# A change to a kernel

A Trainium2 kernel in raw Bass. Each change is traced through the code before it is run; then its result is given, and at the end why.

## The inputs

From the reference program:

~~~python
D_MODEL = 1024
BATCH = 1
SEQ = 512
DEPTH = 1
DEC_BATCH = 8
DEC_SEQ = 4
PAST_LEN = 4096
PAGE_SIZE = 128
MLA_HEADS = 8
QK_NOPE = 64
QK_ROPE = 32
V_HEAD = 64
Q_LORA = 256
KV_LORA = 128
FOX_HEADS = 8
FOX_HEAD_DIM = 64
FOX_W = FOX_HEADS * FOX_HEAD_DIM
MIX_WIDTH = MLA_HEADS * V_HEAD + FOX_W
IN_SIZES = (Q_LORA, KV_LORA, QK_ROPE, FOX_W, FOX_W, FOX_W, FOX_HEADS)
N_IN = sum(IN_SIZES)
IN_SPLITS = tuple(int(v) for v in np.cumsum(IN_SIZES)[:-1])
N_GROUPS = 4
EXPERTS_PER_GROUP = 8
TOP_K = 2
D_EXPERT = 256
Q_BLOCK = 128
ROPE_THETA = 10000.0
EPS = 1e-6
NEG = -1e30
MLA_SCALE = (QK_NOPE + QK_ROPE) ** -0.5
FOX_SCALE = FOX_HEAD_DIM ** -0.5
kernel_name = "hymba_mla_fox_hier_moe_step"
~~~

The reference program's inputs, by name, type and shape:

~~~text
x_prompt: float32 [1, 512, 1024]
x_sample: float32 [8, 4, 1024]
cache_mla_latent: float32 [320, 1, 128, 128]
cache_mla_krope: float32 [320, 1, 128, 32]
cache_fox_k: float32 [320, 1, 128, 8, 64]
cache_fox_v: float32 [320, 1, 128, 8, 64]
cache_fox_logf: float32 [320, 1, 128, 8]
page_table: int32 [8, 32]
c_prompt: float32 [1, 1024]
c_sample: float32 [8, 1024]
w_ada: float32 [1, 1024, 6144]
b_ada: float32 [1, 6144]
g_pre_mix: float32 [1, 1024]
g_post_mix: float32 [1, 1024]
g_pre_ffn: float32 [1, 1024]
g_post_ffn: float32 [1, 1024]
w_in: float32 [1, 1024, 1960]
b_forget: float32 [1, 8]
g_q_lora: float32 [1, 256]
g_kv_lora: float32 [1, 128]
w_uq: float32 [1, 256, 8, 96]
w_uk: float32 [1, 8, 128, 64]
w_uv: float32 [1, 8, 128, 64]
w_o: float32 [1, 1024, 1024]
w_group_router: float32 [1, 1024, 4]
b_group_router: float32 [1, 4]
w_expert_router: float32 [1, 1024, 4, 8]
b_expert_router: float32 [1, 4, 8]
w_gate: float32 [1, 4, 8, 1024, 256]
w_up: float32 [1, 4, 8, 1024, 256]
w_down: float32 [1, 4, 8, 256, 1024]
~~~

## The kernel

This version passes the check below. Parts that the changes do not touch are left out, as marked.

~~~python
from contextlib import ExitStack
import numpy as np
import concourse.bass as bass
from concourse import mybir
F32 = mybir.dt.float32
I32 = mybir.dt.int32
U32 = mybir.dt.uint32
ALU = mybir.AluOpType
ACT = mybir.ActivationFunctionType
AX = mybir.AxisListType
P = 128
D = 1024
KD = D // P
SEQ, NB, NS = 512, 8, 4
RS = NB * NS
PT = SEQ // P
NT = PT + 1
TOK = SEQ + RS
H = 8
QL, KL, R, NOPE, VH, FD = 256, 128, 32, 64, 64, 64
# ... lines 21 to 27 left out
EXP = NG * NE
CAP = 96
SIDE = CAP // 32
GW, DW = 2 * F * SIDE // 4, D * SIDE // 4
OB = 128
KB = 1 - (CAP - TOK) // OB
OVER = 2 * TOK // (CAP + 1)
SLOTS = EXP * CAP + OVER * OB
EMPTY = 8192.0
# ... lines 37 to 43 left out
QD = D // 4
def side_by_side(tab):
    at, where, parts = 0, {}, []
    for name, a in tab.items():
        where[name] = (at, a.shape[1])
        at += a.shape[1]
        parts.append(a.astype(np.float32))
    return np.concatenate(parts, axis=1), where
def constants():
    p = np.arange(P)
    tab = {}
    tab["ident"] = np.eye(P)
    tab["causal"] = np.where(p[None, :] <= p[:, None], 0.0, NEG)
    tab["later"] = p[:, None] > p[None, :]
    tab["negtri"] = -1.0 * np.concatenate([p[:, None] <= p[None, :], np.ones((P, SEQ - P))], axis=1)
    j, h = p // H, p % H
    tab["same_later"] = (h[:, None] == h[None, :]) & (j[:, None] > j[None, :])
    tab["same"] = h[:, None] == h[None, :]
    g, hh = p // HQ, (p % HQ) // NS
    tab["spread"] = np.concatenate(
        [(j[:, None] == CJ * c + g[None, :]) & (h[:, None] == hh[None, :]) for c in range(4)], axis=1)
    tab["mod32"] = (p[:, None] % HQ) == (p[None, :] % HQ)
    half = R // 2
    inv = np.power(np.float32(10000.0), (-np.arange(half, dtype=np.float32) / np.float32(half)))
    pos = np.zeros((P, NT), np.float32)
    pos[:, :PT] = (np.arange(SEQ).reshape(PT, P)).T
    pos[:, PT] = PAST + p % NS
    ang = pos[:, :, None] * inv[None, None, :]
    tab["cos"] = np.cos(ang).reshape(P, -1)
    tab["sin"] = np.sin(ang).reshape(P, -1)
    m = np.zeros((P, RS))
    r = np.arange(RS)
    m[:RS] = -1.0 * ((r[:, None] // NS == r[None, :] // NS) & (r[:, None] <= r[None, :]))
    tab["negtri_new"] = m
    m = np.zeros((P, HQ))
    m[:H] = np.arange(H)[:, None] == np.arange(HQ)[None, :] // NS
    tab["spread_new"] = m
    m = np.zeros((P, 2 * NS))
    m[:HQ] = np.tile(np.where(np.arange(NS)[None, :] <= (np.arange(HQ) % NS)[:, None], 0.0, NEG), (1, 2))
    tab["mask_new"] = m
    m = np.zeros((P, P))
    m[0] = 1
    tab["sel_prompt"] = m
    m = np.zeros((P, RS))
    m[1:1 + NB] = np.arange(NB)[:, None] == r[None, :] // NS
    tab["sel_sample"] = m
    tab["quarter"] = (p % QPP)[:, None]
    tab["first8"] = np.tile(8.0 - np.arange(8), (P, 1))
    return side_by_side(tab)
def moe_constants():
# ... lines 94 to 99 stand in the diff
    tab["empty"] = np.full((P, SLOTS // P), EMPTY)
    return side_by_side(tab)
class Units:
    def __init__(self, names):
        self.at = {n: i for i, n in enumerate(names)}
        self.per = [(len(names) + 1) // 2, len(names) // 2]
    def bank(self, name):
        return self.at[name] % 2
    def before(self, name, b):
        i = self.at[name]
# ... lines 110 to 115 left out
def layer(nc, a, o, cst, where, h2_rows, slot_rows, y_rows, cst2, where2):
    U = Units(LOOP_UNITS)
    with ExitStack() as ctx:
        ps = ctx.enter_context(nc.psum_tensor("ps", [P, 4096], F32))
# ... lines 120 to 123 left out
        def sb(n, at=None):
            r, off = at or (region(n), 0)
            return r[:, off:off + n]
        def plus(at, n):
            return at[0], at[1] + n
        def split(v, **k):
            (key, n), = k.items()
            return v.rearrange(f"p (a {key}) -> p a {key}", **k)
        s = {}
        def sem(name):
            if name not in s:
                s[name] = ctx.enter_context(nc.semaphore(name))
            return s[name]
        def bank(i, n=512):
            return ps[:, 512 * i:512 * i + n]
        ctab = sb(cst.shape[1])
        C = {k: ctab[:, at:at + n] for k, (at, n) in where.items()}
        ident = C["ident"]
        X0 = (region(NT * D), 0)
        x = split(sb(NT * D, X0), b=D)
        HT0 = (region(KD * TOK), 0)
        hT = split(sb(KD * TOK, HT0), b=TOK)
        G = sb(2 * D)
# ... lines 147 to 150 left out
        QA0 = (region(H * TOK), 0)
        qabsT = split(sb(H * TOK, QA0), b=TOK)
        ckvT = sb(TOK)
# ... lines 154 to 171 left out
        SCR = (region(52900 - used[0]), 0)
        ring = [split(sb(4096, plus(SCR, 4096 * i)), b=512) for i in range(3)]
        R2 = plus(SCR, 3 * 4096)
        ring.append(split(sb(4096, X0), b=512))
# ... lines 176 to 178 left out
        HOME = [0, 1, 2, 0, 1, 2, 0, 3, 1, 2, 0, 3, 1, 2, 0, 3]
        USE = LOADS[:13] + LOADS[14:] + [LOADS[13]]
        ada_banks = (2, 4, 5)
        xn = [sb(D, plus(R2, 6144)), sb(D, plus(R2, 7168))]
        zc = split(sb(NT * CIN, R2), b=CIN)
        cqT = split(sb(2 * TOK, plus(R2, 2120)), b=TOK)
# ... lines 185 to 192 left out
        c9 = sb(D, R2)
        cs9 = sb(D, plus(R2, D))
# ... lines 195 to 198 left out
        kTs = split(sb(2 * CJ * 512, HT0), b=512)
        lfT = sb(256, plus(HT0, 4096))
        mixn = split(sb(PT * D, X0), b=D)
# ... lines 202 to 239 left out
        wo = split(sb(KD * D, SCR), b=D)
        gb = sb(D, plus(SCR, 8192))
        gbs = sb(D, plus(SCR, 9216))
        yt = [sb(D, plus(SCR, 10240)), sb(D, plus(SCR, 11264))]
        xn2 = [sb(D, plus(SCR, 12288)), sb(D, plus(SCR, 13312))]
# ... lines 245 to 250 left out
        wgu = [split(sb(KD * 2 * F, at), b=2 * F) for at in (ZF0, QA0, SCR, plus(SCR, 6144))]
        wdn = [split(sb(2 * D, at), b=D) for at in (plus(ZF0, 4096), EW, plus(SCR, 4096), plus(SCR, 10240))]
        hg = [sb(D, plus(EW, 2048)), sb(D, plus(EW, 3072))]
        gu_s, act_s = sb(GW, plus(EW, 4096)), split(sb(2 * CAP, plus(EW, 4480)), b=CAP)
        actT = split(sb(2 * CAP, plus(EW, 4672)), b=CAP)
        hgT = split(sb(KD * CAP, HT0), b=CAP)
        ysb = [sb(D, plus(HT0, D)), sb(D, plus(HT0, 2 * D))]
        pair = [[sb(D, plus(SCR, D * (2 * t + j)) if t < PT else plus(ZF0, D * j)) for j in range(2)] for t in range(NT)]
        ysum = [sb(D, plus(ZF0, 4 * D)), sb(D, plus(ZF0, 5 * D))]
        qflat = qr.rearrange("p t n -> p (t n)")
        pick = [split(qflat[:, 160 * j:160 * j + 160], b=EXP) for j in range(2)]
# ... lines 262 to 267 stand in the diff
        placei = split(krT4[:, 20:20 + 2 * NT], b=NT).bitcast(U32)
        wsel = split(krT4[:, 40:40 + 2 * NT], b=NT)
        over = krT4[:, 64:64 + P]
        overT, rank, osel = krT4[:, 304:304 + P], krT4[:, 193:194], krT4[:, 280:280 + OVER]
        ybase = krT4[:, 432:432 + EXP]
        olistf = krT4[:, 204:204 + OVER + 1]
        olisti = krT4[:, 224:224 + OVER + 1].bitcast(I32)
        ocolf, otokf = krT4[0:CAP, 250:251], krT4[0:CAP, 251:252]
        opairi, otoki = krT4[0:CAP, 252:253].bitcast(U32), krT4[0:CAP, 253:254].bitcast(U32)
        KIND_F, KIND_M = 0, 1
        block = ctx.enter_context(nc.Block())
        rows = [P] * PT + [RS]
        names = ["g_pre_mix", "g_post_mix", "g_pre_ffn", "g_post_ffn"]
        def zdst(i, t):
            r = rows[t]
            return zc[0:r, t, :] if i == 0 else zf[0:r, t, (i - 1) * 512:i * 512]
        @block.sync
        def _(sp):
# ... lines 286 to 294 left out
            for n in range(16):
                r = HOME[n]
                held = [i for i in range(n) if HOME[i] == r]
                if held:
                    sp.wait_ge(sem("ring_used"), USE.index(LOADS[held[-1]]) + 1)
# ... lines 300 to 311 left out
                if n == 2:
                    sp.wait_ge(sem("tables"), 2)
                    b_ada = a["b_ada"].rearrange("l (b g i) -> l b g i", g=4, i=512)
                    for g in range(4):
                        sp.dma_start(modadd[32 * g:32 * g + 9, :, :], b_ada[:, :, g, :].broadcast_to([9, 3, 512])).then_inc(sem("g_in"), 16)
                    for nme, b, g0 in zip(names, (0, 1, 2, 2), (2, 0, 0, 2)):
                        for h in range(2):
                            g = g0 + h
                            sp.dma_start(modmul[32 * g:32 * g + 9, b, :], a[nme][:, h * 512:(h + 1) * 512].broadcast_to([9, 512])).then_inc(sem("g_in"), 16)
                if n == 3:
                    for ap, nme in ((gq, "g_q_lora"), (gkv, "g_kv_lora"), (bfg, "b_forget"), (brt[:, 0:NG], "b_group_router")):
                        sp.dma_start(ap, a[nme].broadcast_to([P, ap.shape[1]])).then_inc(sem("vec_in"), 16)
                    sp.dma_start(brt[:, NG:36], a["b_expert_router"].rearrange("l g e -> l (g e)").broadcast_to([P, 32])).then_inc(sem("vec_in"), 16)
# ... lines 325 to 342 left out
            for b in range(NB):
                sp.wait_ge(sem("pv_done0"), b)
                sp.wait_ge(sem("pv_done1"), b)
                sp.dma_start(vnew[0:NS, :], o["s_fv"][bass.ds(b, 1), 0].rearrange("b s h d -> (b s) (h d)")).then_inc(sem("new_in"), 16)
                sp.dma_start(cnew[0:NS, :], o["s_ckv"][bass.ds(b, 1), 0].rearrange("b s n -> (b s) n")).then_inc(sem("new_in"), 16)
# ... lines 348 to 352 left out
            sp.dma_start(moe_tab, cst2).then_inc(sem("const2_in"), 16)
            sp.wait_ge(sem("const2_in"), 16)
            sp.dma_start(slot_rows.rearrange("(p n) o -> p (n o)", p=P), C2["empty"]).then_inc(sem("const2_in"), 16)
# ... lines 356 to 365 left out
            def load_expert(e, q, done, parts=3):
                for src, dst in ((wg, wgu[q][:, :, 0:F]), (wu, wgu[q][:, :, F:2 * F]), (wd, wdn[q][:, :, :]))[:parts]:
                    sp.dma_start(dst, src[bass.ds(e, 1)].rearrange("e p k f -> (e p) k f")).then_inc(done, 16)
            for q in range(2):
                load_expert(q, q, sem(f"ew_in{q}"))
            for t in range(NT):
                sp.wait_ge(sem("h2_a"), t + 1)
                sp.dma_start(h2_rows[t * P:t * P + rows[t], :], h2r[t][0:rows[t], :]).then_inc(sem(f"h2_out{t % 2}"), 16)
            sp.wait_ge(sem("x1_done"), NT)
            load_expert(2, 2, sem("ew_in2"))
            sp.wait_ge(sem("h2_out0"), 48)
            sp.wait_ge(sem("h2_out1"), 32)
            load_expert(3, 3, sem("ew_in3"))
            with sp.Fori(1, EXP // 4) as i:
                for q in range(4):
                    sp.wait_ge(sem("gu"), 4 * i + q - 3)
                    load_expert(4 * i + q, q, sem(f"ew_in{q}"), parts=2)
# ... lines 383 to 388 stand in the diff
                        sp.wait_ge(sem("down"), EXP + 2 * m)
                    e = sp.value_load(olisti[0:1, m:m + 1], min_val=0, max_val=EXP - 1)
                    load_expert(e, 0, sem("ew_in0"))
                    for half in range(2):
                        n = 2 * m + half
                        if n:
                            sp.wait_ge(sem("y_over"), 16 * n)
                        at = EXP * CAP + OB * m + half * (OB - CAP)
                        sp.dma_start(ocolf, slot_rows[at:at + CAP, :], allow_slow_non_contiguous=True).then_inc(sem("ocol_in"), 16)
                sp.drain()
            sp.wait_ge(sem("olist"), 2)
            for t in range(NT):
                if t >= 3:
                    sp.wait_ge(sem(f"pair_in{t % 3}"), 32)
                for j in range(2):
                    sp.dma_start(pair[t][j][0:rows[t], :], y_rows[j * TOK + t * P:j * TOK + t * P + rows[t], :]).then_inc(sem(f"pair_in{t % 3}"), 16)
            for t in range(NT):
                sp.wait_ge(sem("y_done"), t + 1)
                dst = o["y_prompt"][0, t * P:(t + 1) * P, :] if t < PT else o["y_sample"].rearrange("b s n -> (b s) n")
                sp.dma_start(dst, x[0:rows[t], t, :]).then_inc(sem("y_out"), 16)
            sp.wait_ge(sem("y_out"), 16 * NT)
        @block.gpsimd
        def _(pool):
# ... lines 412 to 423 left out
            pool.tensor_scalar(basef, basef, float(QPP), C["quarter"], ALU.mult, ALU.add).then_inc(sem("idx"), 1)
# ... lines 425 to 428 left out
            for c in range(NC):
                pool.tensor_scalar(c_idx[:, c * NB:(c + 1) * NB], basef, float(NC), float(c), ALU.mult, ALU.add).then_inc(sem("idx"), 1)
# ... lines 431 to 439 left out
            def gather(dst, rows_, index, done):
                pool.indirect_dma_start(out=dst, out_offset=None, in_=rows_,
                                        in_offset=bass.IndirectOffsetOnAxis(ap=index, axis=0)).then_inc(done, 16)
# ... lines 443 to 467 left out
                            last = ("k", mn_ * CJ + CJ - 1)
                            pool.wait_ge(sem(f"t_ready{U.bank(last)}"), U.before(last, mb) + 1)
                        else:
                            pool.wait_ge(sem("fox_pv"), NC * mb + mn_ - NC + 1)
                    if b or n >= 4:
                        keys(b, n)
            pool.wait_ge(sem("mixT_d"), PT)
            pool.wait_ge(sem("mixT_a"), PT)
            pool.memset(x[:, PT, :], 0.0).then_inc(sem("x_zeroed"), 1)
            pool.wait_ge(sem("loop_done"), 3)
# ... lines 478 to 503 stand in the diff
            def rows_load(q, index):
                return pool.indirect_dma_start(out=hg[q][0:CAP, :], out_offset=None, in_=h2_rows,
                                               in_offset=bass.IndirectOffsetOnAxis(ap=index, axis=0),
                                               bounds_check=TOK - 1, oob_is_err=False)
            def rows_store(q, index):
                return pool.indirect_dma_start(out=y_rows, in_=ysb[q][0:CAP, :], in_offset=None,
# ... lines 510 to 515 stand in the diff
                    rows_load(n % 2, toki[:, n:n + 1]).then_inc(sem(f"hg_in{n % 2}"), 16)
                for m in ([n - 3] if n < EXP else range(EXP - 3, EXP)):
                    if m >= 0:
                        pool.wait_ge(sem("y_taken"), 2 * (m + 1))
                        rows_store(m % 2, pairi[:, m:m + 1]).then_inc(sem(f"y_out{m % 2}"), 16)
            pool.wait_ge(sem("y_out0"), 16 * (EXP // 2))
            pool.wait_ge(sem("y_out1"), 16 * (EXP // 2))
# ... lines 523 to 537 stand in the diff
                    pool.wait_ge(sem("y_over"), 16 * (n + 1))
                pool.drain()
            pool.nop().then_inc(sem("olist"), 1)
        @block.scalar
        def _(act):
            act.wait_ge(sem("c_in"), 32)
            act.activation(cs9[0:9, :], c9[0:9, :], ACT.Silu).then_inc(sem("cs"), 1)
            def norm_stats(v):
                for t in range(NT):
                    if t:
                        act.wait_ge(sem("sq"), NT * v + t)
                    act.activation(ps[:, 0:D], x[:, t, :], ACT.Square, accum_out=st[:, t:t + 1]).then_inc(sem("sq"), 1)
# ... lines 550 to 617 left out
            for b in range(NB):
# ... lines 619 to 659 left out
                for j in range(0, NJ, 2):
                    k_copy(j)
                    if j == 8:
                        act.wait_ge(sem("p_scored"), 8 * b)
                        act.activation(qa_h, qabsT[:, bass.ds(b, 1), 0:SEQ].rearrange("p a n -> p (a n)"), ACT.Copy).then_inc(sem("p_staged"), 1)
                    if j == 12:
                        act.activation(fqk_h[:, :, 0:FD], zf[:, 0:PT, bass.ds(b * FD, FD)], ACT.Copy, scale=FOX_SCALE).then_inc(sem("p_staged"), 1)
                        act.activation(fqk_h[:, :, FD:2 * FD], zf[:, 0:PT, bass.ds(b * FD + FW, FD)], ACT.Copy).then_inc(sem("p_staged"), 1)
                    if j == 16:
                        act.activation(qr_h[:, :, :], qr[:, 0:PT, bass.ds(b * R, R)], ACT.Copy).then_inc(sem("p_staged"), 1)
# ... lines 670 to 700 left out
            for i, t in enumerate(ORDER):
                r = rows[t]
# ... lines 703 to 723 left out
            def h2_copy(t):
                act.wait_ge(sem("h2_ps"), t + 1)
# ... lines 726 to 729 left out
                act.activation(h2r[t][0:rows[t], :], hbank(t)[0:rows[t], :], ACT.Copy).then_inc(sem("h2_a"), 1)
# ... lines 731 to 743 left out
            def act_gate(n):
# ... lines 745 to 747 left out
                act.activation(act_s[:, :, :], split(bank(3, 2 * P), b=P)[:, :, 0:CAP], ACT.Silu).then_inc(sem("silu"), 1)
            w_down = a["w_down"].rearrange("l g e (k p) n -> (l g e) p k n", p=P)
            def act_out(n, q, more=True):
                act.wait_ge(sem("down"), n + 1)
                if more:
                    act.dma_start(wdn[q][:, :, :], w_down[bass.ds(n + 4, 1)].rearrange("e p k n -> (e p) k n")).then_inc(sem(f"ew_in{q}"), 16)
# ... lines 754 to 756 left out
            def y_main(dst):
                return act.activation(split(dst[0:CAP, 0:DW], b=DW // 2), split(ps[0:CAP, 2048:3072], b=512)[:, :, 0:DW // 2], ACT.Copy)
# ... lines 759 to 773 left out
            act.wait_ge(sem("olist"), 1)
            flag = act.value_load(olisti[0:1, OVER:OVER + 1], min_val=0, max_val=OVER)
            with act.If(flag > 0):
                act.wait_ge(sem("y_out1"), 16 * (EXP // 2))
                act.wait_ge(sem("y_out0"), 16 * (EXP // 2))
                for n in range(2 * OVER):
# ... lines 780 to 782 left out
                    act.activation(act_s[:, :, :], split(bank(3, 2 * P), b=P)[:, :, 0:CAP], ACT.Silu).then_inc(sem("silu"), 1)
# ... lines 784 to 788 left out
            for t in range(NT):
                r = rows[t]
                act.wait_ge(sem("ysum"), t + 1)
                act.activation(pair[t][0][0:r, :], ysum[t % 2][0:r, :], ACT.Square, accum_out=st[0:r, 30 + t:31 + t]).then_inc(sem("row_sq"), 1)
# ... lines 793 to 795 left out
        def _(pe):
            def mm(out, l, r, start=True, stop=True):
                return pe.matmul(out, l, r, start=start, stop=stop, skip_group_check=True)
# ... lines 799 to 964 left out
            for b in range(NB):
# ... lines 966 to 985 left out
                def suffix_sums():
# ... lines 987 to 994 left out
                    mm(sbank[:, P:2 * P], trep, C["later"], False, True).then_inc(sem("suf_ps"), 1)
# ... lines 996 to 1052 left out
                for c in range(NC):
                    l = mm(ps[:, c * P:(c + 1) * P], C["spread"][:, c % 4 * P:(c % 4 + 1) * P], sufT[:, c // 4, :], False, True)
# ... lines 1055 to 1097 left out
                def p_pv(m):
                    taken(("pt", m))
                    tb = give(("po", m))
                    for t in range(m // 2 + 1):
                        v = cv[:, t, :] if m % 2 == KIND_M else zf[:, t, bass.ds(b * FD + 2 * FW, FD)]
# ... lines 1103 to 1121 left out
                for t in range(PT):
                    l = mm(tb[:, t * VH:(t + 1) * VH], ckvT[:, t * P:(t + 1) * P], wuv[:, bass.ds(b, 1), :].rearrange("p a n -> p (a n)"))
# ... lines 1124 to 1156 left out
                for k in range(2):
                    mm(misc[:, 360 + 2 * k:361 + 2 * k], C["mod32"], sm[:, k:k + 1], True, False)
                    l = mm(misc[:, 360 + 2 * k:361 + 2 * k], C["mod32"][0:HQ, :], smn[0:HQ, k:k + 1], False, True)
# ... lines 1160 to 1187 left out
                given("om", mm(tb[:, 0:HQ], Osb[:, P:2 * P], C["mod32"][:, 0:HQ]))
# ... lines 1189 to 1202 left out
            def gate_rows(v):
                for half in range(2):
                    mm(bank(4 + half), C["sel_prompt"][0:9, :], G[0:9, v * D + half * 512:v * D + half * 512 + 512])
                    l = mm(bank(6 + half)[0:RS, :], C["sel_sample"][0:9, :], G[0:9, v * D + half * 512:v * D + half * 512 + 512])
# ... lines 1207 to 1211 left out
            def project(i):
# ... lines 1213 to 1218 left out
                if t == PT:
                    for k in range(KD):
                        for g in range(4):
                            l = mm(bank(0)[HQ * g:HQ * g + HQ, 0:QD], hT[:, k, SEQ:TOK], wo[:, k, QD * g:QD * g + QD], k == 0, k == KD - 1)
# ... lines 1223 to 1227 left out
            def transpose_in(i):
                r = rows[ORDER[i]]
# ... lines 1230 to 1237 left out
            def logits(i):
                t = ORDER[i]
                r = rows[t]
# ... lines 1241 to 1259 left out
            transpose_in(4)
            logits(4)
            for t in range(NT):
                r = rows[t]
                if t == 0:
                    pe.wait_ge(sem("lg_d"), NT)
                if t >= 2:
                    pe.wait_ge(sem("h2_a"), t - 1)
                for k in range(KD):
                    l = tr(hbank(t)[0:r, k * P:(k + 1) * P], hT[:, k, t * P:t * P + r])
# ... lines 1270 to 1280 stand in the diff
            pe.wait_ge(sem("routing"), 3)
            mm(bank(2)[:, P:P + 1], C["negtri"][:, 0:P], overT[:, 0:1])
# ... lines 1283 to 1289 stand in the diff
                return l
            def gate_up(q):
                for k in range(KD):
                    for g in range(SIDE):
                        mm(bank(2)[HQ * g:HQ * g + HQ, 0:GW], hgT[:, k, HQ * g:HQ * g + HQ], wgu[q][:, k, 0:GW], k == 0, k == KD - 1)
                    for g in range(SIDE):
                        l = mm(bank(2)[CAP:P, g * P:(g + 1) * P], hgT[:, k, HQ * g:HQ * g + HQ], wgu[q][:, k, GW:2 * F], k == 0 and g == 0, k == KD - 1)
                return l
            def act_T():
                for k in range(SIDE):
                    l = tr(bank(3)[:, k * P:(k + 1) * P], gu_s[:, k * P:(k + 1) * P])
                return l
            def down(q):
# ... lines 1303 to 1307 left out
                def side(k, g):
                    return mm(bank(4 + g // 2)[CAP:P, g % 2 * F:g % 2 * F + F], actT[:, k, HQ * g:HQ * g + HQ],
                              wdn[q][:, k, DW:D], k == 0 and g % 2 == 0, k == 1)
# ... lines 1311 to 1351 left out
            pe.wait_ge(sem("olist"), 1)
            flag = pe.value_load(olisti[0:1, OVER:OVER + 1], min_val=0, max_val=OVER)
# ... lines 1354 to 1370 left out
        def _(dve):
            link = [0]
            def then(ins):
                link[0] += 1
                ins.then_inc(sem("dve_chain"), 1)
                dve.wait_ge(sem("dve_chain"), link[0])
            tt, ts, cp, stt = dve.tensor_tensor, dve.tensor_scalar, dve.tensor_copy, dve.scalar_tensor_tensor
# ... lines 1378 to 1382 left out
            then(ts(modadd[64:128, 0, :], modadd[64:128, 0, :], 1.0, None, ALU.add))
            then(ts(modadd[0:64, 2, :], modadd[0:64, 2, :], 1.0, None, ALU.add))
            def ada_rows(b):
                dve.wait_ge(sem("ring_used"), (4, 10, 15)[b])
                then(tt(modq[b % 2], bank(ada_banks[b]), modadd[:, b, :], ALU.add))
                tt(modq[b % 2], modq[b % 2], modmul[:, b, :], ALU.mult).then_inc(sem("mod_rows"), 1)
                if b:
                    dve.wait_ge(sem("mod_rows"), b + 1)
                    for h in range(2):
                        at = 32 * (2 * (b - 1) + h)
                        cp(G[0:9, (b - 1) * D + h * 512:(b - 1) * D + (h + 1) * 512], modq[b % 2][at:at + 9, :]).then_inc(sem("G_rows"), 1)
# ... lines 1394 to 1401 left out
            def norm_modulate(v, xb):
                dve.wait_ge(sem("sq"), NT * v + NT)
                ts(st[:, 0:NT], st[:, 0:NT], 1.0 / D, EPS, ALU.mult, ALU.add).then_inc(sem("ms"), 1)
                dve.wait_ge(sem("rt"), v + 1)
                then(dve.reciprocal(st[:, 5:5 + NT], st[:, 0:NT]))
                for t in range(NT + 1):
                    if t < NT:
                        if t >= 2:
                            dve.wait_ge(sem("xn_used"), NT * v + t - 1)
                        ts(xb[t % 2], x[:, t, :], st[:, 5 + t:6 + t], None, ALU.mult).then_inc(sem("xn"), 1)
# ... lines 1412 to 1415 left out
                    if t >= 1:
                        m = t - 1
                        dve.wait_ge(sem("xn_used"), NT * v + m + 1)
                        if m < PT:
                            for k in range(KD // 2, KD):
                                ts(hT[:, k, m * P:(m + 1) * P], hbank(m)[:, k * P:(k + 1) * P], modT[:, 16 * v + 8 + k, 0:1],
                                   modT[:, 16 * v + k, 0:1], ALU.mult, ALU.add).then_inc(sem(f"hT_d{v}"), 1)
                        else:
                            src = split(hbank(m), b=P)[:, :, 0:RS].rearrange("p k (b s) -> p k b s", s=NS)
                            dst = hT[:, :, SEQ:TOK].rearrange("p k (b s) -> p k b s", s=NS)
                            sh = modT[:, 16 * v:16 * v + 8, 1:9].unsqueeze(3).broadcast_to([P, KD, NB, NS])
                            sc = modT[:, 16 * v + 8:16 * v + 16, 1:9].unsqueeze(3).broadcast_to([P, KD, NB, NS])
                            tt(dst, src, sc, ALU.mult).then_inc(sem(f"hT_d{v}"), 1)
                            dve.wait_ge(sem(f"hT_d{v}"), 4 * PT + 1)
                            tt(dst, dst, sh, ALU.add).then_inc(sem(f"hT_d{v}"), 1)
# ... lines 1431 to 1450 left out
            ts(st[:, 10:15], st[:, 10:15], 1.0 / QL, EPS, ALU.mult, ALU.add).then_inc(sem("lms"), 1)
            ts(st[:, 15:20], st[:, 15:20], 1.0 / KL, EPS, ALU.mult, ALU.add).then_inc(sem("lms"), 1)
            def rotate(dst1, dst2, s1, s2, cos, sin, t3):
# ... lines 1454 to 1458 left out
                return tt(dst2, t3[2], t3[0], ALU.add)
            cos, sin = split(C["cos"], b=16), split(C["sin"], b=16)
# ... lines 1461 to 1466 left out
            then(tt(xb_, zc[:, :, kc + R:CIN], bfg.unsqueeze(1).broadcast_to([P, NT, H]), ALU.add))
            stt(fl(tmp[1]), fl(tmp[0]), -1.0, fl(tmp[0]), ALU.mult, ALU.max).then_inc(sem("forget_d"), 1)
            dve.wait_ge(sem("lrt"), 1)
            then(dve.reciprocal(st[:, 10:20], st[:, 10:20]))
            for t in range(NT):
                then(stt(zc[:, t, 0:QL], zc[:, t, 0:QL], st[:, 10 + t:11 + t], gq, ALU.mult, ALU.mult))
                ins = stt(ckvn[:, t, :], zc[:, t, QL:QL + KL], st[:, 15 + t:16 + t], gkv, ALU.mult, ALU.mult)
                if t < NT - 1:
                    then(ins)
            ins.then_inc(sem("rows_ready"), 1)
            dve.wait_ge(sem("rows_ready"), 2)
            then(ts(tmp[2][:, 0:1, 0:1], C["ident"][:, 0:1].unsqueeze(1), 1.0, None, ALU.mult))
            cp(krrep.rearrange("p t (r n) -> p t r n", r=4), krn[:, 0:PT, :].unsqueeze(2).broadcast_to([P, PT, 4, R])).then_inc(sem("repeated"), 1)
            dve.wait_ge(sem("forget_a"), 1)
            ts(fl(tmp[1]), fl(tmp[1]), 1.0, None, ALU.add).then_inc(sem("forget_d"), 1)
            dve.wait_ge(sem("forget_a"), 2)
            stt(lfn.rearrange("p a b -> p (a b)"), fl(tmp[0]), 0.0, fl(tmp[1]), ALU.min, ALU.subtract).then_inc(sem("rows_ready"), 1)
# ... lines 1484 to 1496 left out
            def out_of(ins):
                ins.then_inc(sem("prep_taken"), 1)
            out_of(cp(wukT[:, :, :], split(turn(), b=P)))
            for t in range(NT):
                r = rows[t]
# ... lines 1502 to 1505 left out
            then(cp(ckvT[:, SEQ:TOK], tb[:, 0:RS]))
# ... lines 1507 to 1511 left out
            for t in range(NT):
                r = rows[t]
# ... lines 1514 to 1519 left out
            def rotate_q(t):
                cb = lambda v: v[:, t:t + 1, :].broadcast_to([P, H, 16])
# ... lines 1522 to 1534 left out
            cp(qs4[:, :, 1, SEQ:TOK], split(bank(7, H // 2 * RS), b=RS)).then_inc(sem("qabs"), 1)
# ... lines 1536 to 1539 left out
            cp(qrrep[0:RS, :, :].rearrange("p h (r n) -> p h r n", r=4), q4[0:RS, PT].unsqueeze(2).broadcast_to([RS, H, 4, R])).then_inc(sem("repeated"), 1)
# ... lines 1541 to 1548 left out
            for b in range(NB):
                loc = [0]
                PER = CHAIN_PER
                def nxt(ins):
                    loc[0] += 1
                    ins.then_inc(sem("dve_loop"), 1)
# ... lines 1555 to 1564 left out
                ts(diag[0:64, :, 0:4], fqTs[0:64, :, bass.ds(b * NS, NS)], FOX_SCALE, None, ALU.mult).then_inc(sem("q_staged"), 1)
                ts(diag[64:128, :, 4:8], fqTs[64:128, :, bass.ds(b * NS, NS)], FOX_SCALE, None, ALU.mult).then_inc(sem("q_staged"), 1)
                cp(split(qa_b, b=NS), qabsT[:, :, bass.ds(b * NS + SEQ, NS)]).then_inc(sem("q_staged"), 1)
                cp(split(qr_b, b=NS), qrT4s[:, :, bass.ds(b * NS, NS)]).then_inc(sem("q_staged"), 1)
                cp(krn_b[0:R, :], krTs[0:R, bass.ds(b * NS, NS)]).then_inc(sem("q_staged"), 1)
                cp(ncum_b[0:H, :], ncumN[0:H, bass.ds(b * NS, NS)]).then_inc(sem("q_staged"), 1)
                dve.wait_ge(sem("p_scored"), 8 * b)
                tt(fkTa[64:64 + H, :], ncumT[64:64 + H, :], ident[64:64 + H, bass.ds(b + 64, 1)].broadcast_to([H, SEQ]), ALU.mult).then_inc(sem("fk_cum"), 1)
# ... lines 1573 to 1585 left out
                def max_all(k):
# ... lines 1587 to 1589 left out
                    nxt(dve.tensor_reduce(mx, row, AX.X, ALU.max))
                    cp(split(mx4[0:1, 160 * k:160 * k + P], b=HQ), mx.unsqueeze(1).broadcast_to([1, 4, HQ])).then_inc(sem(f"mx{k}"), 1)
# ... lines 1592 to 1594 left out
                def p_largest(i):
# ... lines 1596 to 1599 left out
                    nxt(tt(sc[:, qb * P:n], sc[:, qb * P:n], C["causal"], ALU.add))
                    if k == KIND_F:
                        dve.tensor_reduce(nm[:, i:i + 1], sc, AX.X, ALU.max, negate=True).then_inc(sem("p_max"), 1)
                    else:
                        nxt(dve.tensor_reduce(nm[:, i:i + 1], sc, AX.X, ALU.max, negate=True))
                        ts(nm[:, i:i + 1], nm[:, i:i + 1], MLA_SCALE, None, ALU.mult).then_inc(sem("p_max"), 1)
# ... lines 1606 to 1611 left out
                def p_out(m):
# ... lines 1613 to 1616 left out
                    nxt(ts(mixn[:, m // 2, bass.ds(b * VH + at, VH)], tb[:, 0:VH], prc[:, m:m + 1], None, ALU.mult))
# ... lines 1618 to 1623 left out
                nxt(dve.tensor_reduce(tot, lfb.rearrange("p j h -> p h j"), AX.X, ALU.add))
                cp(totrep[:, :, :], tot.unsqueeze(1).broadcast_to([P, 16, H])).then_inc(sem("tot"), 1)
# ... lines 1626 to 1636 left out
                nxt(tt(SN[0:HQ, :, :], split(bank(7)[0:HQ, 0:2 * NS], b=NS), split(C["mask_new"][0:HQ, :], b=NS), ALU.add))
                dve.tensor_reduce(mn[0:HQ, :], SN[0:HQ, :, :], AX.X, ALU.max).then_inc(sem("mn"), 1)
# ... lines 1639 to 1642 left out
                dve.tensor_reduce(m2[:, 0:1], ps[:, 0:1024], AX.X, ALU.max).then_inc(sem("max0"), 1)
# ... lines 1644 to 1655 left out
                dve.tensor_reduce(m2[:, 1:2], ps[:, 1024:2048], AX.X, ALU.max).then_inc(sem("max1"), 1)
# ... lines 1657 to 1687 left out
                ts(Osb[:, 0:P], bank(6)[:, 0:P], rin[:, 0:1], None, ALU.mult).then_inc(sem("osb"), 1)
                ts(Osb[:, P:2 * P], bank(6)[:, P:2 * P], rin[:, 1:2], None, ALU.mult).then_inc(sem("osb"), 1)
# ... lines 1690 to 1692 left out
                nxt(cp(mixTs[0:64, :, bass.ds(b * NS, NS)], of[0:64, :, 0:NS]))
                cp(mixTs[64:128, :, bass.ds(b * NS, NS)], of[64:128, :, NS:2 * NS]).then_inc(*took("of"))
                tb = take("om")
                cp(olT[:, :, bass.ds(b * NS, NS)], split(tb[:, 0:HQ], b=NS)).then_inc(*took("om"))
# ... lines 1697 to 1701 left out
            cp(hT[:, 0:4, SEQ:TOK], split(bank(7)[:, 0:4 * RS], b=RS)).then_inc(sem("mixTs"), 1)
            cp(hT[:, 4:8, SEQ:TOK], mixTs[:, :, :]).then_inc(sem("mixTs"), 1)
# ... lines 1704 to 1714 left out
            def modulate_tile(i):
                t = ORDER[i]
                dve.wait_ge(sem("xn_used"), NT + i + 1)
                if t < PT:
                    for k in range(KD // 2, KD):
                        ts(hT[:, k, t * P:(t + 1) * P], hbank(i)[:, k * P:(k + 1) * P], modT[:, 24 + k, 0:1],
                           modT[:, 16 + k, 0:1], ALU.mult, ALU.add).then_inc(sem("hT_d1"), 1)
                else:
                    src = split(hbank(i), b=P)[:, :, 0:RS].rearrange("p k (b s) -> p k b s", s=NS)
                    dst = hT[:, :, SEQ:TOK].rearrange("p k (b s) -> p k b s", s=NS)
                    sh = modT[:, 16:24, 1:9].unsqueeze(3).broadcast_to([P, KD, NB, NS])
                    sc = modT[:, 24:32, 1:9].unsqueeze(3).broadcast_to([P, KD, NB, NS])
                    tt(dst, src, sc, ALU.mult).then_inc(sem("hT_d1"), 1)
                    dve.wait_ge(sem("hT_d1"), 4 * i + 1)
                    tt(dst, dst, sh, ALU.add).then_inc(sem("hT_d1"), 1)
            def logits_out(i):
                t = ORDER[i]
                r = rows[t]
                dve.wait_ge(sem("lg_ps"), i + 1)
                tt(lg[0:r, t, :], hbank(i)[0:r, 0:36], brt[0:r, :], ALU.add).then_inc(sem("lg_d"), 1)
            for i, t in enumerate(ORDER):
                r = rows[t]
# ... lines 1737 to 1739 left out
                ts(st[0:r, 20 + t:21 + t], st[0:r, 20 + t:21 + t], 1.0 / D, EPS, ALU.mult, ALU.add).then_inc(sem("row_ms"), 1)
                dve.wait_ge(sem("row_rt"), i + 1)
                then(dve.reciprocal(st[0:r, 25 + t:26 + t], st[0:r, 20 + t:21 + t]))
                then(stt(yt[0][0:r, :], src, st[0:r, 25 + t:26 + t], g[0:r, :], ALU.mult, ALU.mult))
                tt(x[0:r, t, :], x[0:r, t, :], yt[0][0:r, :], ALU.add).then_inc(sem("x1_done"), 1)
# ... lines 1745 to 1749 left out
                ts(st[0:r, t:t + 1], st[0:r, t:t + 1], 1.0 / D, EPS, ALU.mult, ALU.add).then_inc(sem("ms"), 1)
# ... lines 1751 to 1754 left out
                ts(xn2[i % 2][0:r, :], x[0:r, t, :], st[0:r, 5 + t:6 + t], None, ALU.mult).then_inc(sem("xn"), 1)
# ... lines 1756 to 1761 left out
            then(dve.tensor_reduce(v5, lg[:, :, 0:NG], AX.X, ALU.max))
            tt(ge, lg[:, :, 0:NG], v5.unsqueeze(2).broadcast_to([P, NT, NG]), ALU.subtract).then_inc(sem("router_d"), 1)
            dve.wait_ge(sem("router_a"), 1)
            gw = rtmp[0][:, 5:10]
            then(dve.tensor_reduce(v5, ge, AX.X, ALU.add))
            then(dve.reciprocal(gw, v5))
            then(tt(ge, ge, gw.unsqueeze(2).broadcast_to([P, NT, NG]), ALU.mult))
            then(dve.tensor_reduce(gw, ge, AX.X, ALU.max))
            def first_largest(hot, vals, top, n, scr):
                order = C["first8"][:, 0:n].unsqueeze(1).broadcast_to([P, NT, n])
                then(tt(hot, vals, top.unsqueeze(2).broadcast_to([P, NT, n]), ALU.is_equal))
                then(tt(hot, hot, order, ALU.mult))
                then(dve.tensor_reduce(scr, hot, AX.X, ALU.max))
                then(tt(hot, order, scr.unsqueeze(2).broadcast_to([P, NT, n]), ALU.is_equal))
# ... lines 1776 to 1781 left out
            for g in range(NG):
                dst = es if g == 0 else t8
                then(tt(dst, l8[:, :, g, :], hotg[:, :, g:g + 1].broadcast_to([P, NT, NE]), ALU.mult))
                if g:
                    then(tt(es, es, t8, ALU.add))
            then(dve.tensor_reduce(v5, es, AX.X, ALU.max))
            tt(es, es, v5.unsqueeze(2).broadcast_to([P, NT, NE]), ALU.subtract).then_inc(sem("router_d"), 1)
# ... lines 1789 to 1791 left out
            then(dve.tensor_reduce(w1, es, AX.X, ALU.max))
            first_largest(hot1, es, w1, NE, scr)
            then(stt(t8, hot1, -2.0, es, ALU.mult, ALU.add))
            then(dve.tensor_reduce(w2, t8, AX.X, ALU.max))
            first_largest(hot2, t8, w2, NE, scr)
            then(tt(scr, w1, w2, ALU.add))
            then(dve.reciprocal(v5, scr))
            then(tt(v5, v5, gw, ALU.mult))
            then(tt(wsel[:, 0, :], w1, v5, ALU.mult))
            then(tt(wsel[:, 1, :], w2, v5, ALU.mult))
            dve.wait_ge(sem("const2_in"), 16)
            for j, hot in enumerate((hot1, hot2)):
                c4 = pick[j].rearrange("p t (g e) -> p t g e", g=NG)
                for g in range(NG):
# ... lines 1806 to 1818 stand in the diff
            then(ts(rank, bank(2)[:, P:P + 1], -1.0, None, ALU.mult))
            dve.wait_ge(sem("routing"), 3)
            then(ts(osel, C2["ranks"], rank, overT[:, 0:1], ALU.is_equal, ALU.mult))
            then(ts(ybase, split(bank(2)[:, 2 * P:3 * P], b=KB - 1)[:, :, 0], -float(OB), float(EXP * CAP - CAP - OB), ALU.mult, ALU.add))
            first = C2["expert"].unsqueeze(1).broadcast_to([P, NT, EXP])
            then(tt(yplace[:, :, :], place[:, :, :], ybase.unsqueeze(1).broadcast_to([P, NT, EXP]), ALU.add))
            then(ts(scr32[:, :, :], place[:, :, :], float(CAP), None, ALU.is_ge))
            then(stt(place[:, :, :], place[:, :, :], float(EXP), first, ALU.mult, ALU.add))
            then(tt(yplace[:, :, :], yplace[:, :, :], place[:, :, :], ALU.subtract))
            then(tt(yplace[:, :, :], yplace[:, :, :], scr32[:, :, :], ALU.mult))
            then(tt(yplace[:, :, :], yplace[:, :, :], place[:, :, :], ALU.add))
            ts(osel, osel, C2["over_expert"], None, ALU.mult).then_inc(sem("routing"), 1)
            for j in range(2):
                then(tt(scr32[:, :, :], pick[j][:, :, :], yplace[:, :, :], ALU.mult))
                then(dve.tensor_reduce(placef[:, j, :], scr32[:, :, :], AX.X, ALU.add))
            dve.wait_ge(sem("over_ps"), 3)
            then(ts(olistf[:, 0:OVER], bank(2)[:, 0:OVER], -1.0, None, ALU.mult))
            dve.tensor_reduce(olistf[:, OVER:OVER + 1], over, AX.X, ALU.add).then_inc(sem("placed"), 1)
            def rows_in():
                return cp(hgT[:, :, :], split(ps[:, 0:D], b=P)[:, :, 0:CAP])
            def act_in():
                up = split(bank(3, GW), b=P)
                tt(actT[:, 0, :], act_s[:, 0, :], up[:, 2, 0:CAP], ALU.mult)
                return tt(split(actT[:, 1, :], b=HQ), split(act_s[:, 1, :], b=HQ), up[:, :, CAP:P], ALU.mult)
            def y_sides(dst):
                for g in range(SIDE):
                    l = cp(dst[HQ * g:HQ * g + HQ, DW:D], bank(4 + g // 2)[CAP:P, g % 2 * F:g % 2 * F + F])
# ... lines 1846 to 1870 left out
            dve.wait_ge(sem("olist"), 1)
            flag = dve.value_load(olisti[0:1, OVER:OVER + 1], min_val=0, max_val=OVER)
# ... lines 1873 to 1886 left out
            def combine(t):
                r = rows[t]
# ... lines 1889 to 1891 left out
                then(ts(ysum[t % 2][0:r, :], pair[t][0][0:r, :], wsel[0:r, 0, t:t + 1], None, ALU.mult))
                stt(ysum[t % 2][0:r, :], pair[t][1][0:r, :], wsel[0:r, 1, t:t + 1], ysum[t % 2][0:r, :], ALU.mult, ALU.add).then_inc(sem("ysum"), 1)
            combine(0)
            for t in range(NT):
                r = rows[t]
                g = gb if t < PT else gbs
                dve.wait_ge(sem("row_sq"), NT + t + 1)
                ts(st[0:r, 30 + t:31 + t], st[0:r, 30 + t:31 + t], 1.0 / D, EPS, ALU.mult, ALU.add).then_inc(sem("row_ms"), 1)
# ... lines 1900 to 1906 left out
                then(stt(yt[0][0:r, :], ysum[t % 2][0:r, :], st[0:r, 35 + t:36 + t], g[0:r, :], ALU.mult, ALU.mult))
                tt(x[0:r, t, :], x[0:r, t, :], yt[0][0:r, :], ALU.add).then_inc(sem("y_done"), 1)
# ... lines 1909 to 1913 left out
_OUTS = [("y_prompt", (1, SEQ, D)), ("y_sample", (NB, NS, D)),
# ... lines 1915 to 1918 left out
def kernel(**inputs):
# ... lines 1920 to 1924 left out
    arrays, ins, outs = {}, {}, {}
    for name in _INS:
        arr = _np.ascontiguousarray(inputs[name])
        arrays[f"in_{name}_dram"] = arr
        ins[name] = nc.dram_tensor(f"in_{name}_dram", arr.shape, _mybir.dt.from_np(arr.dtype), kind="ExternalInput").ap()
# ... lines 1930 to 1932 left out
    for i, (name, shape) in enumerate(_OUTS):
        outs[name] = nc.dram_tensor(f"out_{i}_dram", shape, _mybir.dt.float32, kind="ExternalOutput").ap()
    h2_rows = nc.dram_tensor("h2_rows", (TOK, D), _mybir.dt.float32, kind="Internal").ap()
    slot_rows = nc.dram_tensor("slot_rows", (SLOTS, 1), _mybir.dt.float32, kind="Internal").ap()
    y_rows = nc.dram_tensor("y_rows", (2 * TOK, D), _mybir.dt.float32, kind="Internal").ap()
# ... lines 1938 to 1940 left out
    layer(nc, ins, outs, cst, where, h2_rows, slot_rows, y_rows, cst2, where2)
    r = _run(nc, [arrays], core_ids=[0])
    return tuple(r.results[0][f"out_{i}_dram"] for i in range(len(_OUTS)))
~~~

## The check

Each version is built for the chip and then run in the instruction-level simulator with its race detector on. The run must end, and the outputs must be finite and agree with the reference within bounds. A version can fail by a data race, a semaphore race, a deadlock, NaN or inf, wrong values, a read of memory that it has not written, or a refusal by the build. The simulator fills memory that was never written with NaN and refuses most reads of bytes that still belong to an earlier tile.

## Change 1, to the kernel above

~~~diff
--- before.py
+++ after.py
@@ -94,6 +94,8 @@
     p = np.arange(P)
     tab = {}
     tab["pair"] = np.concatenate([j * TOK + np.arange(NT)[None, :] * P + p[:, None] for j in range(2)], axis=1)
+    tab["pair1"] = tab["pair"] + 1.0
+    tab["slots"] = np.tile(np.arange(CAP), (P, 1))
     tab["expert"] = np.tile(np.arange(EXP), (P, 1))
     tab["over_expert"] = (p // (KB - 1))[:, None]
     tab["ranks"] = np.tile(1 + np.arange(OVER), (P, 1))
@@ -262,6 +264,8 @@
         both, place, yplace, scr32 = [split(qflat[:, 160 * j:160 * j + 160], b=EXP) for j in range(2, 6)]
         tabf, tokf = qflat[0:CAP, 960:960 + EXP], qflat[0:CAP, 1000:1000 + EXP]
         pairi, toki = qflat[0:CAP, 1040:1040 + EXP].bitcast(U32), qflat[0:CAP, 1080:1080 + EXP].bitcast(U32)
+        in_slot = split(sb(2 * NT * CAP, plus(HT0, 3 * D)), b=CAP)
+        of_pair = split(sb(2 * NT * EXP, plus(HT0, 3 * D + 2 * NT * CAP)), b=EXP)
         moe_tab = ncumT[:, 0:cst2.shape[1]]
         C2 = {k: moe_tab[:, at:at + n] for k, (at, n) in where2.items()}
         placef = split(krT4[:, 0:2 * NT], b=NT)
@@ -383,6 +387,7 @@
             sp.wait_ge(sem("olist"), 1)
             flag = sp.value_load(olisti[0:1, OVER:OVER + 1], min_val=0, max_val=OVER)
             with sp.If(flag > 0):
+                sp.wait_ge(sem("scattered"), 32 * NT)
                 sp.wait_ge(sem("down"), EXP)
                 for m in range(OVER):
                     if m:
@@ -478,26 +483,9 @@
             for q in range(2):
                 pool.memset(hg[q], 0.0).then_inc(sem("x_zeroed"), 1)
             pool.wait_ge(sem("placed"), 1)
-            pool.wait_ge(sem("const2_in"), 16)
-            pool.tensor_copy(placei[:, :, :], placef[:, :, :]).then_inc(sem("placei"), 1)
-            pool.tensor_copy(olisti, olistf).then_inc(sem("olist"), 1)
-            pool.wait_ge(sem("placei"), 1)
-            pool.wait_ge(sem("const2_in"), 32)
-            for t in range(NT):
-                for j in range(2):
-                    pool.indirect_dma_start(out=slot_rows, in_=C2["pair"][0:rows[t], j * NT + t:j * NT + t + 1], in_offset=None,
-                                            out_offset=bass.IndirectOffsetOnAxis(ap=placei[0:rows[t], j, t:t + 1], axis=0)
-                                            ).then_inc(sem("scattered"), 16)
-            pool.wait_ge(sem("scattered"), 32 * NT)
-            pool.dma_start(tabf, slot_rows[0:EXP * CAP, :].rearrange("(p n) o -> p (n o)", p=CAP)).then_inc(sem("scattered"), 16)
-            pool.wait_ge(sem("scattered"), 32 * NT + 16)
-            pool.tensor_scalar(tokf, tabf, float(TOK), -float(TOK), ALU.is_ge, ALU.mult).then_inc(sem("placei"), 1)
-            pool.wait_ge(sem("placei"), 2)
-            pool.tensor_tensor(tokf, tokf, tabf, ALU.add).then_inc(sem("placei"), 1)
-            pool.wait_ge(sem("placei"), 3)
             pool.tensor_copy(toki, tokf).then_inc(sem("placei"), 1)
             pool.tensor_copy(pairi, tabf).then_inc(sem("placei"), 1)
-            pool.wait_ge(sem("placei"), 5)
+            pool.wait_ge(sem("placei"), 2)
             pool.wait_ge(sem("x_zeroed"), 4)
             pool.wait_ge(sem("h2_out0"), 48)
             pool.wait_ge(sem("h2_out1"), 32)
@@ -510,6 +498,10 @@
                                                out_offset=bass.IndirectOffsetOnAxis(ap=index, axis=0),
                                                bounds_check=2 * TOK - 1, oob_is_err=False)
             for n in range(EXP + 1):
+                if n == 2:
+                    pool.wait_ge(sem("placed"), 2)
+                    pool.tensor_copy(placei[:, :, :], placef[:, :, :]).then_inc(sem("placei"), 1)
+                    pool.tensor_copy(olisti, olistf).then_inc(sem("olist"), 1)
                 if n < EXP:
                     if n >= 2:
                         pool.wait_ge(sem("h_ps"), n - 1)
@@ -523,15 +515,23 @@
             pool.wait_ge(sem("olist"), 1)
             flag = pool.value_load(olisti[0:1, OVER:OVER + 1], min_val=0, max_val=OVER)
             with pool.If(flag > 0):
+                pool.wait_ge(sem("const2_in"), 32)
+                pool.wait_ge(sem("placei"), 3)
+                for t in range(NT):
+                    for j in range(2):
+                        pool.indirect_dma_start(out=slot_rows, in_=C2["pair"][0:rows[t], j * NT + t:j * NT + t + 1], in_offset=None,
+                                                out_offset=bass.IndirectOffsetOnAxis(ap=placei[0:rows[t], j, t:t + 1], axis=0)
+                                                ).then_inc(sem("scattered"), 16)
+                pool.wait_ge(sem("scattered"), 32 * NT)
                 for n in range(2 * OVER):
                     pool.wait_ge(sem("ocol_in"), 16 * (n + 1))
                     pool.tensor_scalar(otokf, ocolf, float(TOK), -float(TOK), ALU.is_ge, ALU.mult).then_inc(sem("placei"), 1)
-                    pool.wait_ge(sem("placei"), 5 + 4 * n + 1)
+                    pool.wait_ge(sem("placei"), 3 + 4 * n + 1)
                     pool.tensor_tensor(otokf, otokf, ocolf, ALU.add).then_inc(sem("placei"), 1)
-                    pool.wait_ge(sem("placei"), 5 + 4 * n + 2)
+                    pool.wait_ge(sem("placei"), 3 + 4 * n + 2)
                     pool.tensor_copy(otoki, otokf).then_inc(sem("placei"), 1)
                     pool.tensor_copy(opairi, ocolf).then_inc(sem("placei"), 1)
-                    pool.wait_ge(sem("placei"), 5 + 4 * n + 4)
+                    pool.wait_ge(sem("placei"), 3 + 4 * n + 4)
                     rows_load(0, otoki).then_inc(sem("hg_in0"), 16)
                     pool.wait_ge(sem("y_taken"), 2 * (EXP + n + 1))
                     rows_store(0, opairi).then_inc(sem("y_over"), 16)
@@ -1270,11 +1270,13 @@
                 l.then_inc(sem("h2_ps"), 1)
             pe.wait_ge(sem("routing"), 1)
             pe.wait_ge(sem("h2_a"), NT)
-            cnt_ps = split(bank(3)[:, 0:(NT + 1) * EXP], b=EXP)
-            for t in range(NT + 1):
-                for u in range(min(t + 1, NT)):
-                    w = C["negtri"][:, 0:P] if u == t else C["negtri"][:, P:2 * P]
-                    l = mm(cnt_ps[:, t, :], w, both[:, u, :], u == 0, u == min(t, NT - 1))
+            mm(bank(3)[:, 0:NT * EXP], C["negtri"][:, 0:P], both.rearrange("p t e -> p (t e)"), True, False)
+            mm(bank(3)[:, EXP:NT * EXP], C["negtri"][:, P:2 * P], scr32[:, 0:NT - 1, :].rearrange("p t e -> p (t e)"), False, True)
+            mm(bank(3)[:, NT * EXP:(NT + 1) * EXP], C["negtri"][:, P:2 * P], scr32[:, NT - 1, :]).then_inc(sem("cnt_ps"), 1)
+            for i in range(2 * NT):
+                if i % NT == 0:
+                    pe.wait_ge(sem("in_slot"), i // NT + 1)
+                l = mm(bank(2)[0:CAP, 3 * P:3 * P + EXP], in_slot[:, i, :], of_pair[:, i, :], i == 0, i == 2 * NT - 1)
             l.then_inc(sem("cnt_ps"), 1)
             pe.wait_ge(sem("routing"), 2)
             tr(bank(2)[:, 0:P], over).then_inc(sem("over_ps"), 1)
@@ -1283,7 +1285,7 @@
             mm(bank(2)[:, 2 * P:3 * P], overT, C["negtri"][:, 0:P]).then_inc(sem("over_ps"), 1)
             pe.wait_ge(sem("routing"), 4)
             mm(bank(2)[:, 0:OVER], C["negtri"][:, P:2 * P], osel).then_inc(sem("over_ps"), 1)
-            pe.wait_ge(sem("placed"), 1)
+            pe.wait_ge(sem("placed"), 2)
             def rows_T(q2):
                 for k in range(KD):
                     l = tr(ps[:, k * P:(k + 1) * P], hg[q2][:, k * P:(k + 1) * P])
@@ -1806,13 +1808,35 @@
                     then(tt(c4[:, :, g, :], hot, hotg[:, :, g:g + 1].broadcast_to([P, NT, NE]), ALU.mult))
                 then(dve.memset(pick[j][32:64, PT, :], 0.0))
                 then(dve.memset(pick[j][64:128, PT, :], 0.0))
-            tt(both[:, :, :], pick[0][:, :, :], pick[1][:, :, :], ALU.add).then_inc(sem("routing"), 1)
+            then(tt(both[:, :, :], pick[0][:, :, :], pick[1][:, :, :], ALU.add))
+            then(cp(scr32[:, 0, :], both[:, 0, :]))
+            for t in range(1, NT):
+                ins = tt(scr32[:, t, :], scr32[:, t - 1, :], both[:, t, :], ALU.add)
+                if t < NT - 1:
+                    then(ins)
+            ins.then_inc(sem("routing"), 1)
+            dve.wait_ge(sem("h2_ps"), NT)
+            for j in range(2):
+                then(tt(of_pair[:, j * NT:(j + 1) * NT, :], pick[j][:, :, :],
+                        C2["pair1"][:, j * NT:(j + 1) * NT].unsqueeze(2).broadcast_to([P, NT, EXP]), ALU.mult))
             dve.wait_ge(sem("cnt_ps"), 1)
             cnt_ps = split(bank(3)[:, 0:(NT + 1) * EXP], b=EXP)
             then(ts(place[:, :, :], cnt_ps[:, 0:NT, :], -1.0, -1.0, ALU.mult, ALU.add))
+            for j in range(2):
+                then(tt(scr32[:, :, :], pick[j][:, :, :], place[:, :, :], ALU.mult))
+                then(dve.tensor_reduce(placef[:, j, :], scr32[:, :, :], AX.X, ALU.add))
+                tt(in_slot[:, j * NT:(j + 1) * NT, :], C2["slots"].unsqueeze(1).broadcast_to([P, NT, CAP]),
+                   placef[:, j, :].unsqueeze(2).broadcast_to([P, NT, CAP]), ALU.is_equal).then_inc(sem("in_slot"), 1)
             for k in range(1, KB):
                 then(ts(split(over, b=KB - 1)[:, :, k - 1], cnt_ps[:, NT, :], -1.0 - CAP - OB * (k - 1), None, ALU.is_le))
             dve.sem_inc(sem("routing"), 1)
+            dve.wait_ge(sem("cnt_ps"), 2)
+            held = bank(2)[0:CAP, 3 * P:3 * P + EXP]
+            then(ts(tokf, held, 0.0, EMPTY, ALU.is_equal, ALU.mult))
+            then(stt(tabf, held, -1.0, tokf, ALU.add, ALU.add))
+            then(ts(tokf, tabf, float(TOK), -float(TOK), ALU.is_ge, ALU.mult))
+            tt(tokf, tokf, tabf, ALU.add).then_inc(sem("placed"), 1)
+            dve.wait_ge(sem("in_slot"), 2)
             dve.wait_ge(sem("over_ps"), 1)
             cp(overT, bank(2)[:, 0:P]).then_inc(sem("routing"), 1)
             dve.wait_ge(sem("over_ps"), 2)
~~~

### Trace

1. The hunks in order.
   - `moe_constants` gains `pair1` (10 columns) and `slots` (96 columns).
   - `in_slot` (960 columns) and `of_pair` (320 columns) appear at HT0+3072 and HT0+4032.
   - Sync: `sp.wait_ge(sem("scattered"), 32 * NT)` inside the If.
   - Pool: the scatter and reload of `slot_rows` leave the main path; `placei` counts shrink to 2 there.
   - Pool: at `n == 2`, a wait for `placed` 2, then the copies to `placei` and `olisti`.
   - Pool: the scatter moves into the overflow If, with bases 3 + 4n.
   - PE: the counts in bank 3 come from three matmuls; ten more go to `bank(2)[0:CAP, 384:416]`; `cnt_ps` now reaches 2.
   - PE: the wait on `placed` becomes 2.
   - DVE: prefix sums in `scr32`, `of_pair`, `in_slot`, then `tabf` and `tokf` out of bank 2; `placed` reaches 2.

2. Space. KD*TOK = 8*544 = 4352 columns in HT0. 3072+960+320 = 4352, an exact fit. `ysb` ends at 3072 and `hgT` at 768, so neither meets the new tiles. `moe_tab` has 10+10+96+32+1+11+35 = 195 columns. `fkTa` uses `ncumT` rows as SEQ = 512 wide, so it holds them.

3. Do the new tiles overwrite live `hT`? Columns 3072 onward belong to k = 5, 6, 7, read by the h2 transposes. DVE first executes `dve.wait_ge(sem("h2_ps"), NT)`, and each t increments `h2_ps` after its last k. All five are complete before `of_pair` is written. Closed.

4. Can that wait hang? PE already had to pass `h2_a` NT after `routing` 1 before giving `cnt_ps`, which DVE awaited. DVE gives `routing` 1 before waiting for `h2_ps`, so no new cycle is visible.

5. Counts by hand. The first matmul writes 160 columns with start; the second adds `scr32[t-1]` to columns 32:160 without start. With t = 0 nothing is added, with t = 2 the sum of tiles 0 and 1, with t = 4 the sum of tiles 0 to 3. The third writes columns 160:192 from `scr32[4]`, the total. Its start clears the bank's bits, not its data, and nothing accumulates on the first group afterwards. The `cnt_ps` increment is on the third matmul; the Trainium skill states that matmuls complete in program order. The values are right.

6. `scr32` hazards. `ins.then_inc(sem("routing"), 1)` publishes its last write, with the earlier ones chained. DVE rewrites `scr32` only after `cnt_ps` 1. `placef` is read by the unchained `in_slot` operations and rewritten much later, after `dve.wait_ge(sem("in_slot"), 2)`. That line closes the write-after-read.

7. The table. `in_slot` is 1 where `placef` equals the slot; `of_pair` is pair+1 at the chosen expert. The matmul contracts 128 partitions into [96, 32], row = place, column = expert, as the old index place*32+expert gave. On the sample tile, partitions 32:128 have `pick` 0, so `placef` is 0 and `in_slot[...,0]` is 1, times zero: no contribution. A place of 96 or above matches no slot. An empty cell gives 0-1+8192 = 8191 in `tabf`, 7647 in `tokf`; both exceed the bounds 1087 and 543 and are skipped. A cell for pair 544 gives 545-1 = 544 and token 0. `stt` reads one PSUM tensor, `held`, and SBUF `tokf`, which is legal.

8. Pool counts. `toki` and `pairi` bring `placei` to 2; the copy at n = 2 brings 3; the overflow trip n = 0 awaits 4, 5, 7; n = 21 awaits 88, 89, 91. `placed` 1 follows the chained `tabf` and the last `tokf`. The removed `const2_in` 32 wait reappears in the If ahead of the scatter, and sync's `slot_rows` reads wait for all 160 of `scattered`. Closed.

9. PE and DVE around `cnt_ps` 2. DVE order: `in_slot` 1, `in_slot` 2, `over`, `dve.sem_inc(sem("routing"), 1)` bringing `routing` to 2, then `dve.wait_ge(sem("cnt_ps"), 2)`, then `ts(tokf, held, ...)` and `stt(tabf, held, ...)`. PE order: ten matmuls, `l.then_inc(sem("cnt_ps"), 1)`, `pe.wait_ge(sem("routing"), 2)`, `tr(bank(2)[:, 0:P], over)`. No deadlock: `routing` 2 does not depend on `cnt_ps` 2.

10. Does anything hold that transpose while DVE reads `held`? `routing` 2 was given before DVE began waiting for `cnt_ps` 2, so it cannot report that `held` has been read. `routing` 3 comes from `cp(overT, ...)`, later still, and PE does not need it before the transpose. DVE's wait on `over_ps` 1 stands after both `held` reads. So the transpose and the two reads are unordered in both directions, and both become ready at about the tenth matmul's completion.

11. Is it a conflict, the columns being 0:128 against 384:416? Both are in bank 2. The transpose writes partitions 0:128, four quadrants; `held` is partitions 0:96, three of them. The Trainium skill's PSUM page says two engines on one bank and quadrant at once raise PSUM_COLLISION even at disjoint columns, and asks for guarding by bank × quadrant rather than by address. The bytes survive as data, since start clears only bits, but the accesses collide.

12. The neighbours confirm the contrast. `mm(bank(2)[:, P:P + 1], ...)` awaits `routing` 3, after the `overT` copy; the `osel` matmul awaits `routing` 4, after the `rank` and `ybase` reads; `gate_up` comes after `placed` 2, following the `olistf` read. Each of those bank 2 handovers has a wait; the `held` read has none.

13. Weighing. Arithmetic, space, counts and reuse hold on the printed lines. One fault remains: DVE's `held` reads in bank 2 beside PE's transpose into bank 2, ordered by nothing and adjacent in time on every run. The forecast is a PSUM bank conflict, reported as a data race; the doubt is only whether the detector judges by bank rather than by byte.

Verdict before the run: it fails with a data race (chance of passing: 16 in 100).

### Result

The version failed with a data race.

~~~text
PsumBankConflict: PSUM bank conflict (core 0): DVE READ(ps) and the earlier PE WRITE(ps) both use PSUM bank 2, partitions 0-31, and nothing orders them: the earlier instruction is PE instruction #5621 and engine DVE is only synchronized with PE instructions through #5620.
Prior Instruction I-10371 :  PE Matmult wait:S[routing]>=2 out=[dt.float32@ps_set+1024:[[4096, 128], [1, 128]]] in=[dt.float32@region2193_set:[[2193, 128], [1, 128]], dt.float32@region27729_set+64:[[512, 128], [1, 128]]] start_tensor_calc=True stop_tensor_calc=True is_transpose=True tile_size=(128, 128) tile_position=(0, 0)  update:S[over_ps]++1
Current Instruction I-15727 : DVE TensorScalarPtr wait:S[cnt_ps]>=2 out=[dt.float32@region29041_set+1000:[[1280, 96], [1, 32]]] in=[dt.float32@ps_set+1408:[[4096, 96], [1, 32]], 0, 8192] op0=AluOpType.is_equal reverse0=False op1=AluOpType.mult reverse1=False apply_transpose=False is_tensor_scalar_addr=False is_scalar_tensor_tensor=False is_tensor_tensor_scan=False negate_second_output=False  update:S[dve_chain]++1
~~~

## Trying a fix

Step 10 found it. PE #5621, `tr(bank(2)[:, 0:P], over)` on `routing` 2, is unordered with the DVE `is_equal` on `held` at `ps_set+1408`; both use bank 2, and `cnt_ps` 2 covers PE only through #5620. `routing` 2 must follow both `held` reads.

~~~diff
--- before.py
+++ after.py
@@ -1830,9 +1830,9 @@
             for k in range(1, KB):
                 then(ts(split(over, b=KB - 1)[:, :, k - 1], cnt_ps[:, NT, :], -1.0 - CAP - OB * (k - 1), None, ALU.is_le))
-            dve.sem_inc(sem("routing"), 1)
             dve.wait_ge(sem("cnt_ps"), 2)
             held = bank(2)[0:CAP, 3 * P:3 * P + EXP]
             then(ts(tokf, held, 0.0, EMPTY, ALU.is_equal, ALU.mult))
             then(stt(tabf, held, -1.0, tokf, ALU.add, ALU.add))
+            dve.sem_inc(sem("routing"), 1)
             then(ts(tokf, tabf, float(TOK), -float(TOK), ALU.is_ge, ALU.mult))
             tt(tokf, tokf, tabf, ALU.add).then_inc(sem("placed"), 1)
~~~

Both reads of `held` go through `then`, whose wait on `dve_chain` precedes the moved increment, so the transpose waits for their completion. The writes of `over` stay ahead of it too. PE gives `cnt_ps` 2 before it waits for `routing` 2, so no cycle arises, and the total of `routing` is unchanged. The remaining risk is a fault that the early stop hid, in the Pool copies at `n == 2` or the overflow branch. Chance of passing: 88 in 100.

The patched version passed the check.

The pass confirms that the moved increment orders the transpose behind both reads of `held`, in the simulator; the patched version was not run on a chip. It cures the fault and gives up the overlap of the transpose with those reads. "must follow both `held` reads" is too strong: `pe.wait_ge(sem("placed"), 1)` before the transpose would order it as well. Whether the overflow branch ran is not shown.

## Why change 1 failed

The deciding rule is the PSUM page's in the Trainium skill: two engines on one bank and quadrant need an order, whatever the columns. Before the change DVE read the counts from bank 3, and no DVE read of bank 2 stood between `routing` 2 and `over_ps` 1. A chip would be harmed when the two accesses overlap: the page gives `PSUM_COLLISION`, status 1004, and mostly wrong data for the colliding reader.

The trace in hindsight. The forecast was right. Step 10 decided it, and step 11 added the shared bank and quadrants. Two timing remarks are guesses that no run measured: "about the tenth matmul's completion" in step 10 and "adjacent in time on every run" in step 13. The missing order needs neither. The result settles step 13's doubt: for two engines in PSUM the checker judges by bank and partitions, not by byte. The pass of the patched version also supports steps 2 to 8 in the simulator, as far as the run exercised them.

To carry over. When a change puts a new matmul result into spare columns of a PSUM bank, check that every access by another engine to the same bank and quadrants is ordered with the reads of the result, whatever its columns. Either that access waits for a semaphore given after the result's last read has completed, or the reads wait for that access to complete. A semaphore that the reading engine gives before the reads orders nothing against them.
